# A change to a kernel

A Trainium2 kernel in raw Bass. Each change is traced through the code before it is run; then its result is given, and at the end why.

## The inputs

From the reference program:

~~~python
D_MODEL = 1024
BATCH = 1
SEQ = 256
DEPTH = 2
N_MIXERS = 2
N_RWKV_LAYERS = (DEPTH + 1) // 2
N_ATTN_LAYERS = DEPTH // 2
RMS_EPS = 1e-6
N_MOD = 6
RWKV_HEAD = 64
RWKV_HEADS = D_MODEL // RWKV_HEAD
D_DECAY_LORA = 64
D_AAA_LORA = 64
D_GATE_LORA = 128
RWKV_GN_EPS = 64e-5
N_DIRS = 2
N_SHIFT_MIX = 6
ATTN_GROUPS = ((128, 1), (512, 4), (2048, 16))
N_GROUPS = len(ATTN_GROUPS)
ATTN_HEADS = 8
ATTN_HEAD_DIM = D_MODEL // ATTN_HEADS
QKV_WIDTH = N_GROUPS * 3 * ATTN_HEADS * ATTN_HEAD_DIM
Q_BLOCK = 64
NEG_INF = -1e30
N_EXPERT_GROUPS = 4
EXPERTS_PER_GROUP = 8
TOP_K_INNER = 2
D_EXPERT = D_MODEL // 4
PLE_DIM = 256
HEAD_DIM = 64
DIFF_HEADS = 4
DSA_HEADS = 8
IDX_HEADS = 8
IDX_DIM = 64
TOPK_MAX = 256
N_GROUPS_2 = 4
TOP_K_IN_GROUP = 2
D_EXPERT_2 = 256
ROPE_THETA = 500000.0
ROT_DIM = HEAD_DIM // 4
Q_BLOCK_2 = 128
LN_EPS = 1e-5
NEG_INF_2 = -1e30
ALPHA = (2 * DEPTH) ** 0.25
BETA = (8 * DEPTH) ** -0.25
DIFF_WIDTH = DIFF_HEADS * 2 * HEAD_DIM
def setup_inputs(seed=0):
    out = dict(first_inputs(seed))
    for name, value in second_inputs(seed + 1).items():
        if name != "x":
            out[name + "_2"] = value
    return out
def setup_inputs(seed=0):
    import zlib
    import numpy as np
    out = dict(_drawn_inputs(seed))
    spreads = {}
    factors = {'norm_tm_g': 3.221,
     'rw_ln_w': 4.915,
     'rw_ln_b': 5.738,
     'moe_router_g_b': 4.126,
     'moe_router_e_b': 4.551,
     'diff_subln_g_2': 8.0,
     'ln1_g_2': 3.022,
     'ln1_b_2': 2.935,
     'b_route_group_2': 8.0,
     'b_route_expert_2': 6.328,
     'ln2_g_2': 3.303,
     'ln2_b_2': 3.112}
    for name, (base, spread) in spreads.items():
        noise = np.random.default_rng([zlib.crc32(name.encode()), seed]).standard_normal(out[name].shape)
        drawn = base * np.exp(spread * noise) if base else spread * noise
        out[name] = __import__('jax').numpy.asarray(drawn.astype(out[name].dtype))
    for name, factor in factors.items():
        out[name] = (out[name] * factor).astype(out[name].dtype)
    return out
~~~

## The kernel

This version passes the check below. Parts that the changes do not touch are left out, as marked.

~~~python
import math
from contextlib import ExitStack
import numpy as np
import concourse.bass as bass
from concourse import mybir
F32 = mybir.dt.float32
I32 = mybir.dt.int32
ALU = mybir.AluOpType
ACT = mybir.ActivationFunctionType
X = mybir.AxisListType.X
MUL, ADD, SUB, MAX = ALU.mult, ALU.add, ALU.subtract, ALU.max
P = 128
T, D = 256, 1024
TILES = T // P
K8 = D // P
DEPTH = 2
SLOTS, SLOT = 12, 2048
HALF = 512
HEADS, HN = 16, 64
CH = 64
RMS_EPS, GN_EPS, LN_EPS = 1e-6, 64e-5, 1e-5
GROUPS = ((128, 1), (512, 4), (2048, 16))
AH, ADH = 8, 128
# ... lines 24 to 30 stand in the diff
TOPK = min(256, T // 4)
ROT = 16
THETA = 500000.0
ALPHA = (2 * DEPTH) ** 0.25
BIG = 1e30
class Signal:
    def __init__(self, sem):
        self.sem, self.base = sem, 0
    def at(self, n):
        return self.base + n
    def close(self, n):
        self.base += n
class Chain:
    def __init__(self, sem):
        self.sem, self.n = sem, 0
    def mark(self, ins):
        self.n += 1
        ins.then_inc(self.sem, 1)
    def link(self, eng, ins):
        self.mark(ins)
        eng.wait_ge(self.sem, self.n)
class Carver:
    def __init__(self, buf, width, start=0):
        self.buf, self.width, self.at = buf, width, start
    def take(self, n):
        assert self.at + n <= self.width, (self.at + n, self.width)
        v = self.buf[:, self.at:self.at + n]
        self.at += n
        return v
# ... lines 60 to 79 stand in the diff
        if i == 0:
            for j in range(3):
                plan.append((f"rkv{j}", jobs(a["rw_w_rkv"][0, j], wide(D))))
            plan.append(("scratch", []))
            plan.append(("rwo", jobs(a["rw_w_o"][0], wide(D))))
# ... lines 85 to 89 left out
    for i in range(DEPTH):
        spans = [(0, D), (D, D), (2 * D, D), (3 * D, SEG["ga"] - 3 * D), (SEG["ga"], D), (SEG["gb"], D)]
        plan.append((f"win{i}", jobs(a["w_in_2"][i], spans)))
        plan.append(("scratch", []))
        plan.append((f"wbd{i}", jobs(a["w_branch_diff_2"][i], wide(D))))
# ... lines 95 to 101 stand in the diff
    k = Core()
    k.nc, k.a = nc, a
    def sb(name, shape, dt=F32):
        return ctx.enter_context(nc.sbuf_tensor(name, shape, dt))
    k.arena = sb("arena", [P, SLOTS * SLOT])
# ... lines 107 to 109 left out
    k.xT = sb("x_features", [P, K8, T])
# ... lines 111 to 113 left out
    k.ident = sb("identity", [P, P])
# ... lines 115 to 118 left out
    k.ps = ctx.enter_context(nc.psum_tensor("ps", [P, 8, HALF], F32))
    def sem(name):
        return ctx.enter_context(nc.semaphore(name))
    k.landed = [sem(f"slot_landed{s}") for s in range(SLOTS)]
    k.used = sem("units_used")
    k.vec_chain = Chain(sem("vector_chain"))
    k.act_chain = Chain(sem("scalar_chain"))
    k.pool_chain = Chain(sem("gpsimd_chain"))
# ... lines 127 to 133 stand in the diff
        if name == "scratch":
            k.stops.append(n)
            continue
# ... lines 137 to 142 stand in the diff
    for n in range(k.issued, min(upto, len(k.plan))):
        src = k.plan[n]
        size = int(np.prod(src.shape[1:]))
        at = (n % SLOTS) * SLOT
# ... lines 147 to 149 left out
        if n >= SLOTS:
            sp.wait_ge(k.used, n - SLOTS + 1)
        sp.dma_start(dst, src).then_inc(k.landed[n % SLOTS], 16)
    k.issued = max(k.issued, min(upto, len(k.plan)))
def ahead(k, sp, end):
    stop = min([s for s in k.stops if s >= end], default=len(k.plan))
    issue(k, sp, end)
    issue(k, sp, min(end + SLOTS, stop))
def landed(k, pe, n):
# ... lines 159 to 176 stand in the diff
                                   w[:, kk, c0:c0 + n], start=(s == 0), stop=(s == rows - 1))
        mm.then_inc(k.used, 1)
def project_features(k, pe, n0, xT, rows, set_):
    for u in range(rows // 2):
        landed(k, pe, n0 + u)
        w = unit(k, n0 + u, D)
        for kk in range(2):
# ... lines 184 to 188 left out
        mm.then_inc(k.used, 1)
def setup_phase(k):
# ... lines 191 to 202 left out
    with k.nc.Block() as block:
        @block.sync
        def _(sp):
            sp.dma_start(k.x[:, :, :], a["x"].rearrange("b (t p) d -> p (b t) d", p=P)).then_inc(k.small_landed.sem, 16)
            sp.dma_start(pos, a["positions_2"].rearrange("b (t p) -> p (b t)", p=P),
                         allow_slow_non_contiguous=True).then_inc(k.small_landed.sem, 16)
            ahead(k, sp, 0)
        @block.gpsimd
        def _(pool):
            link = lambda ins: k.pool_chain.link(pool, ins)
            link(pool.memset(k.ident[:, :], 0.0))
            link(pool.affine_select(out=k.ident[:, :], in_=k.ident[:, :], pattern=[[-1, P]], compare_op=ALU.not_equal,
                                    fill=1.0, base=0, channel_multiplier=1))
        @block.vector
        def _(vec):
# ... lines 218 to 232 left out
            vec.sem_inc(k.vec_done.sem, 1)
# ... lines 234 to 237 left out
        def _(act):
            link = lambda ins: k.act_chain.link(act, ins)
            act.wait_ge(k.vec_done.sem, k.vec_done.at(1))
            link(act.activation(k.sin[:, :, :], red, ACT.Sin))
            link(act.activation(ang, red, ACT.Sin, scale=0.5))
            act.sem_inc(k.act_done.sem, 1)
# ... lines 244 to 246 left out
def ada_phase(k, i):
    a = k.a
    n0 = k.starts[f"ada{i}"]
    c = Carver(k.region, k.region_w)
    ccol, silu = c.take(K8), c.take(K8)
# ... lines 252 to 254 left out
    ones = c.take(P)
# ... lines 256 to 261 left out
    with k.nc.Block() as block:
        @block.sync
        def _(sp):
            ahead(k, sp, n0 + 24)
        @block.scalar
        def _(act):
# ... lines 268 to 270 left out
            act.activation(silu, ccol, ACT.Silu).then_inc(k.act_done.sem, 1)
            act.wait_ge(k.pe_done.sem, k.pe_done.at(1))
            act.activation(k.gate_row[:, :, :], k.ps[:, 1:5, :].rearrange("p (g h) n -> p g (h n)", g=2),
                           ACT.Copy).then_inc(k.act_done.sem, 1)
        @block.tensor
        def _(pe):
            pe.wait_ge(k.act_done.sem, k.act_done.at(1))
            for j in range(6):
                for u in range(4):
                    landed(k, pe, n0 + 4 * j + u)
                    w = unit(k, n0 + 4 * j + u, D)
                    for kk in range(2):
                        s = 2 * u + kk
                        for f in range(K8):
                            mm = pe.matmul(k.ps[:, 0, j * K8 + f:j * K8 + f + 1], w[:, kk, f:D:K8], silu[:, s:s + 1],
                                           start=(j == 0 and s == 0 and f == 0), stop=(s == K8 - 1),
                                           skip_group_check=True)
                    mm.then_inc(k.used, 1)
# ... lines 289 to 294 left out
            mm.then_inc(k.pe_done.sem, 1)
        @block.vector
        def _(vec):
# ... lines 298 to 308 left out
            vec.sem_inc(k.vec_done.sem, 1)
# ... lines 310 to 313 left out
def transposes(k, pe, src, rows, bank0, cols=None):
# ... lines 315 to 319 left out
def to_features_phase(k, src, dst, rows, end, norm=None, copy_out=None):
# ... lines 321 to 326 left out
        def _(sp):
            ahead(k, sp, end)
        if norm is not None:
            @block.scalar
            def _(act):
                act.wait_ge(k.vec_done.sem, k.vec_done.at(1))
                act.activation(rms, rms, ACT.Sqrt).then_inc(k.act_done.sem, 1)
        @block.tensor
        def _(pe):
            if norm is not None:
                pe.wait_ge(k.vec_done.sem, k.vec_done.at(2))
            transposes(k, pe, src if norm is None else xn, rows, 0).then_inc(k.pe_done.sem, 1)
# ... lines 339 to 367 left out
    n0 = k.starts[name]
    with k.nc.Block() as block:
        @block.sync
        def _(sp):
            ahead(k, sp, n0 + 4)
        @block.tensor
        def _(pe):
            project_tokens(k, pe, n0, xT, K8, D, 0)
        @block.vector
        def _(vec):
            link = lambda ins: k.vec_chain.link(vec, ins)
            used_up(k, vec, n0 + 4)
            add_gated(k, vec, link, which, k.region[:, 0:TILES * D])
# ... lines 381 to 385 left out
def v3(ap, a, n):
    return ap.rearrange("p (a n) -> p a n", a=a)
# ... lines 388 to 393 left out
    b.end = c.at
# ... lines 395 to 397 left out
    n0 = k.starts["rkv0"]
# ... lines 399 to 413 left out
        def _(sp):
            ahead(k, sp, n0 + 12)
# ... lines 416 to 477 left out
def rwkv_mix_phase(k, b):
# ... lines 479 to 485 left out
    cum, ein, eneg, ex, eh, lw, ar, kd, bd, kk, rt, bt, kt, bh, kh = (full() for _ in range(15))
# ... lines 487 to 507 left out
    rows = [a["rw_w0"][0, 0], a["rw_a0"][0, 0], a["rw_w0"][0, 1], a["rw_a0"][0, 1], a["rw_k_k"][0], a["rw_k_a"][0],
            a["rw_r_k"][0].rearrange("h n -> (h n)"), a["rw_ln_w"][0], a["rw_ln_b"][0]]
# ... lines 510 to 529 left out
    with k.nc.Block() as block:
        @block.sync
        def _(sp):
            for dst, src in small:
                sp.dma_start(dst, src).then_inc(k.small_landed.sem, 16)
# ... lines 535 to 697 left out
        def _(vec):
# ... lines 699 to 714 left out
            for n, (q, z) in enumerate(batches):
                fs = slice(q * FS, (q + 1) * FS)
                r_, k_, v_ = (t[:, :, fs] for t in (b.r, b.k, b.v))
                if z == 0:
# ... lines 719 to 721 left out
                    vec.sem_inc(k.vec_done.sem, 1)
# ... lines 723 to 756 left out
                for step in range(1, TILE_STEPS, 2):
                    for tile in range(TILES):
# ... lines 759 to 768 left out
                        elif step == 3:
# ... lines 770 to 778 left out
                            flat = inv[:, tile].rearrange("p o w n -> p (o w) n")
# ... lines 780 to 854 left out
    for sig in turn_tile:
        sig.close(len(batches) * TILE_STEPS)
    return og
def route_phase(k, i, end):
    a = k.a
# ... lines 860 to 871 stand in the diff
    sel, oh1, oh2, s8, e2 = (v3(c.take(TILES * PER_GROUP), TILES, PER_GROUP) for _ in range(5))
    cols = v3(c.take(8 * TILES), 8, TILES)
    m0, mm, pg, m1, m2, ex, w1, w2 = (cols[:, j, :] for j in range(8))
# ... lines 875 to 891 left out
    with k.nc.Block() as block:
        @block.sync
        def _(sp):
            for dst, src in small:
                sp.dma_start(dst, src).then_inc(k.small_landed.sem, 16)
            ahead(k, sp, end)
        @block.tensor
        def _(pe):
            pe.wait_ge(k.small_landed.sem, k.small_landed.at(n_small))
            for tile in range(TILES):
                for s in range(K8):
# ... lines 903 to 932 stand in the diff
            def first_best(values, best, onehot, scratch, n):
                link(vec.tensor_reduce(best, values, X, MAX))
                link(vec.tensor_tensor(scratch, values, last(best, n), ALU.is_equal))
                link(vec.tensor_tensor(scratch, scratch, v3(k.desc[:, 0:n], 1, n).to_broadcast([P, TILES, n]), MUL))
                link(vec.tensor_reduce(mm, scratch, X, MAX))
                link(vec.tensor_tensor(onehot, scratch, last(mm, n), ALU.is_equal))
            vec.wait_ge(k.pe_done.sem, k.pe_done.at(1))
# ... lines 940 to 944 left out
            vec.sem_inc(k.vec_done.sem, 1)
# ... lines 946 to 952 left out
            vec.sem_inc(k.vec_done.sem, 1)
            vec.wait_ge(k.act_done.sem, k.act_done.at(1))
            link(vec.tensor_reduce(pg, eg, X, ADD))
            link(vec.reciprocal(pg, pg))
            vec.wait_ge(k.act_done.sem, k.act_done.at(2))
            link(vec.tensor_scalar(w1, ex, 1.0, None, ADD))
# ... lines 959 to 978 stand in the diff
    wg, wu, wd = ((a["moe_w_gate"], a["moe_w_up"], a["moe_w_down"]) if i < DEPTH else
                  (a["w_exp_gate_2"], a["w_exp_up_2"], a["w_exp_down_2"]))
    wg = wg[j].rearrange("g e (p k) f -> (g e) p (k f)", k=K8)
# ... lines 982 to 1086 stand in the diff
        @block.vector
        def _(vec):
            link = lambda ins: k.vec_chain.link(vec, ins)
            add_gated(k, vec, link, 1, k.region[:, 0:TILES * D])
def qkv_phase(k, b):
    n0 = k.starts["qkv"]
# ... lines 1093 to 1096 left out
    jobs = [(g, j) for g in range(len(GROUPS)) for j in range(3)]
    with k.nc.Block() as block:
        @block.sync
        def _(sp):
            ahead(k, sp, n0 + 4 * len(jobs))
# ... lines 1102 to 1111 left out
        def _(act):
            for n, (g, j) in enumerate(jobs):
                used_up(k, act, n0 + 4 * (n + 1))
                src = bank(k, 4 * (n % 2), 4)
                dst = (b.q[:, g], b.k[:, g], b.v[:, g])[j]
                act.activation(dst, v3(src, dst.shape[1], dst.shape[2]), ACT.Copy,
                               scale=ADH ** -0.5 if j == 0 else 1.0).then_inc(k.act_done.sem, 1)
    k.act_done.close(len(jobs))
def dilated_phase(k, b):
# ... lines 1121 to 1132 left out
    def turn(eng, tile, h, done):
        if h * STEPS + done:
            eng.wait_ge(turn_tile[tile].sem, turn_tile[tile].at(h * STEPS + done))
    with k.nc.Block() as block:
        @block.gpsimd
        def _(pool):
            k.pool_chain.link(pool, pool.iota(diff, pattern=[[-P, TILES], [1, T]], base=0, channel_multiplier=-1))
            pool.sem_inc(k.pool_done.sem, 1)
# ... lines 1141 to 1166 left out
        def _(act):
            for h in range(AH):
# ... lines 1169 to 1172 left out
                for tile in range(TILES):
                    turn(act, tile, h, 4)
                    act.activation(pT[:, tile].rearrange("p g n -> p (g n)"), bank(k, 4 * tile + 2, 2)[:, 0:G * T],
                                   ACT.Copy).then_inc(turn_tile[tile].sem, 1)
        @block.vector
        def _(vec):
            link = lambda ins: k.vec_chain.link(vec, ins)
            mark = k.vec_chain.mark
            vec.wait_ge(k.pool_done.sem, k.pool_done.at(1))
# ... lines 1182 to 1209 left out
    for sig in turn_tile:
        sig.close(AH * STEPS)
def rms_rows_phase(k, gain):
# ... lines 1213 to 1215 left out
    with k.nc.Block() as block:
        @block.sync
        def _(sp):
            sp.dma_start(row, gain.partition_broadcast(P)).then_inc(k.small_landed.sem, 16)
        @block.scalar
        def _(act):
            act.wait_ge(k.vec_done.sem, k.vec_done.at(1))
            act.activation(ss, ss, ACT.Sqrt).then_inc(k.act_done.sem, 1)
        @block.vector
        def _(vec):
# ... lines 1226 to 1229 left out
            vec.sem_inc(k.vec_done.sem, 1)
# ... lines 1231 to 1245 left out
        def _(sp):
            sp.dma_start(row, gain.partition_broadcast(P)).then_inc(k.small_landed.sem, 16)
            sp.dma_start(off, bias.partition_broadcast(P)).then_inc(k.small_landed.sem, 16)
            ahead(k, sp, n_used)
        @block.scalar
        def _(act):
            act.wait_ge(k.vec_done.sem, k.vec_done.at(1))
            act.activation(var, var, ACT.Sqrt).then_inc(k.act_done.sem, 1)
# ... lines 1254 to 1291 left out
    b.end = c.at
    return b
def w_in_phase(k, b, i):
    n0 = k.starts[f"win{i}"]
    spans = [(0, D), (D, D), (2 * D, D), (3 * D, SEG["ga"] - 3 * D), (SEG["ga"], D), (SEG["gb"], D)]
    with k.nc.Block() as block:
        @block.sync
        def _(sp):
            ahead(k, sp, n0 + 4 * len(spans))
        @block.tensor
        def _(pe):
            for n, (c0, width) in enumerate(spans):
                if n >= 2:
                    pe.wait_ge(k.act_done.sem, k.act_done.at(n - 1))
                project_tokens(k, pe, n0 + 4 * n, k.xT, K8, width, n % 2)
# ... lines 1307 to 1327 left out
        def _(sp):
            sp.dma_start(lp.rearrange("p j n -> p (j n)"),
                         k.a["diff_lambda_2"][i].rearrange("j n -> (j n)").partition_broadcast(P)).then_inc(k.small_landed.sem, 16)
# ... lines 1331 to 1382 left out
def pair_attention_phase(k, b, i):
# ... lines 1384 to 1395 left out
    def turn(eng, tile, unit_, done):
        n = IDX + unit_ * STEPS + done
        eng.wait_ge(turn_tile[tile].sem, turn_tile[tile].at(n))
    def end(ins, tile):
# ... lines 1400 to 1402 left out
    with k.nc.Block() as block:
        @block.gpsimd
        def _(pool):
            k.pool_chain.link(pool, pool.memset(causal, 0.0))
            for tile in range(TILES):
                k.pool_chain.link(pool, pool.affine_select(out=causal[:, tile], in_=causal[:, tile], pattern=[[-1, T]],
                                                           compare_op=ALU.is_ge, fill=-BIG, base=tile * P,
                                                           channel_multiplier=1))
            pool.sem_inc(k.pool_done.sem, 1)
        @block.tensor
        def _(pe):
            for tile in range(TILES):
                for hd in range(SH):
                    par, pair = hd % 2, hd // 2
# ... lines 1417 to 1421 left out
            for u in range(DH + SH // 2):
# ... lines 1423 to 1437 left out
                for tile in range(TILES):
                    turn(pe, tile, u, 6)
                    for w in range(1 if u < DH else 2):
                        width = P if u < DH else HN
                        c0 = SEG["dv"] + u * P if u < DH else SEG["sv"] + ((u - DH) * 2 + w) * HN
# ... lines 1443 to 1447 left out
        def _(act):
# ... lines 1449 to 1452 left out
            for u in range(DH + SH // 2):
                for tile in range(TILES):
# ... lines 1455 to 1459 left out
                    act.sem_inc(turn_tile[tile].sem, 1)
# ... lines 1461 to 1466 left out
        def _(vec):
# ... lines 1468 to 1470 left out
            vec.wait_ge(k.pool_done.sem, k.pool_done.at(1))
            for tile in range(TILES):
# ... lines 1473 to 1487 left out
                vec.sem_inc(turn_tile[tile].sem, 1)
            for u in range(DH + SH // 2):
# ... lines 1490 to 1496 left out
                for tile in range(TILES):
# ... lines 1498 to 1505 left out
                    else:
                        vec.sem_inc(turn_tile[tile].sem, 1)
# ... lines 1508 to 1516 left out
    for sig in turn_tile:
        sig.close(IDX + (DH + SH // 2) * STEPS)
def subnorm_phase(k, b, i, end):
# ... lines 1520 to 1525 left out
    with k.nc.Block() as block:
        @block.sync
        def _(sp):
            sp.dma_start(gain, k.a["diff_subln_g_2"][i].partition_broadcast(P)).then_inc(k.small_landed.sem, 16)
            ahead(k, sp, end)
        @block.scalar
        def _(act):
            act.wait_ge(k.vec_done.sem, k.vec_done.at(1))
            act.activation(rms, rms, ACT.Sqrt).then_inc(k.act_done.sem, 1)
        @block.vector
        def _(vec):
# ... lines 1537 to 1540 left out
            vec.sem_inc(k.vec_done.sem, 1)
# ... lines 1542 to 1546 left out
            link(vec.tensor_tensor(y, y, v3(gain, 1, P).to_broadcast([P, TILES * DH, P]), MUL))
    k.small_landed.close(16)
    k.vec_done.close(1)
# ... lines 1550 to 1556 stand in the diff
            ahead(k, sp, end)
# ... lines 1558 to 1564 stand in the diff
    b = second_buffers(k)
    w_in_phase(k, b, i)
    rotary_phase(k, b, i)
# ... lines 1568 to 1585 left out
    n0 = k.starts[f"wout{i}"]
    with k.nc.Block() as block:
        @block.sync
        def _(sp):
            ahead(k, sp, n0 + 4)
        @block.tensor
        def _(pe):
            project_tokens(k, pe, n0, mergedT, K8, D, 0)
# ... lines 1594 to 1596 left out
    ple = v3(c.take(TILES * D), TILES, D)
# ... lines 1598 to 1600 left out
        def _(sp):
            sp.dma_start(p_tok, a["p_2"][i, 0].rearrange("(t p) d -> p t d", p=P)).then_inc(k.small_landed.sem, 16)
        @block.vector
        def _(vec):
            vec.wait_ge(k.small_landed.sem, k.small_landed.at(16))
    k.small_landed.close(16)
    to_features_phase(k, p_tok, pT, 2, k.starts[f"pleg{i}"])
    def embed(block, first, end):
        @block.scalar
        def _(act):
            used_up(k, act, first)
            act.activation(ple, v3(bank(k, 0, 4), TILES, D), ACT.Sigmoid).then_inc(k.act_done.sem, 1)
        @block.vector
        def _(vec):
            vec.wait_ge(k.act_done.sem, k.act_done.at(1))
            used_up(k, vec, end)
            k.vec_chain.link(vec, vec.tensor_tensor(ple, ple, v3(bank(k, 4, 4), TILES, D), MUL))
# ... lines 1618 to 1622 left out
def build(nc, a, out, upto=None):
    with ExitStack() as ctx:
# ... lines 1625 to 1628 left out
        for i in range(DEPTH):
            phase(f"ada{i}", lambda i=i: ada_phase(k, i))
            first = "rkv0" if i == 0 else "qkv"
# ... lines 1632 to 1668 left out
            def _(sp):
                sp.dma_start(out.rearrange("b (t p) d -> p (b t) d", p=P), src[:, :, :]).then_inc(k.stored.sem, 16)
                sp.wait_ge(k.stored.sem, k.stored.at(16))
# ... lines 1672 to 1686 left out
~~~

## The check

Each version is built for the chip and then run in the instruction-level simulator with its race detector on. The run must end, and the outputs must be finite and agree with the reference within bounds. A version can fail by a data race, a semaphore race, a deadlock, NaN or inf, wrong values, a read of memory that it has not written, or a refusal by the build. The simulator fills memory that was never written with NaN and refuses most reads of bytes that still belong to an earlier tile.

## Change 1, to the kernel above

~~~diff
--- before.py
+++ after.py
@@ -24,7 +24,10 @@
 N_GROUPS, PER_GROUP = 4, 8
 EXPERTS = N_GROUPS * PER_GROUP
 F = 256
-UNROLL = 4
+PAIRS = EXPERTS // 2
+CAP = P // 2
+UNROLL = 2
+FAR = 1e4
 SEG = dict(dq=0, dk=512, dv=1024, sq=1536, sk=2048, sv=2560, iq=3072, ik=3584, iw=3648, ga=3656, gb=4680)
 W_IN = 5704
 DH, SH = 4, 8
@@ -60,20 +63,20 @@
 class Core:
     pass
 def plan_streams(a):
-    def jobs(w, spans):
+    def jobs(w, spans, per=2):
         rows = w.shape[0] // P
         v = w.rearrange("(p k) n -> p k n", k=rows)
-        return [v[:, 2 * u:2 * u + 2, c0:c0 + n] for c0, n in spans for u in range(rows // 2)]
+        return [v[:, per * u:per * (u + 1), c0:c0 + n] for c0, n in spans for u in range(rows // per)]
     def wide(n):
         return [(c, min(D, n - c)) for c in range(0, n, D)]
     def moe(i, gate, up, down):
         g = gate[i].rearrange("g e (p k) f -> (g e) p (k f)", k=K8)
         u = up[i].rearrange("g e (p k) f -> (g e) p (k f)", k=K8)
         d = down[i].rearrange("g e (p j) n -> (g e) p (j n)", j=2)
-        order = [g[0], u[0]]
-        for e in range(EXPERTS - 1):
-            order += [g[e + 1], u[e + 1], d[e]]
-        return order + [d[EXPERTS - 1]]
+        order = [g[0], u[0], g[1], u[1]]
+        for e in range(0, EXPERTS - 2, 2):
+            order += [g[e + 2], u[e + 2], g[e + 3], u[e + 3], d[e], d[e + 1]]
+        return order + [d[EXPERTS - 2], d[EXPERTS - 1]]
     plan = []
     for i in range(DEPTH):
         plan.append((f"ada{i}", jobs(a["ada_w"][i], wide(6 * D))))
@@ -95,7 +98,7 @@
         plan.append((f"wbs{i}", jobs(a["w_branch_dsa_2"][i], wide(D))))
         plan.append((f"wout{i}", jobs(a["w_out_2"][i], wide(D))))
         plan.append((f"pleg{i}", jobs(a["w_ple_gate_2"][i], wide(D))))
-        plan.append((f"ple{i}", jobs(a["w_ple_2"][i], wide(D))))
+        plan.append((f"ple{i}", jobs(a["w_ple_2"][i], wide(D), per=1)))
         plan.append((f"moe{DEPTH + i}", moe(i, a["w_exp_gate_2"], a["w_exp_up_2"], a["w_exp_down_2"])))
     return plan
 def make_core(nc, ctx, a):
@@ -127,7 +130,11 @@
     k.small_landed, k.stored = Signal(sem("small_landed")), Signal(sem("stored"))
     k.pe_done, k.vec_done = Signal(sem("pe_done")), Signal(sem("vec_done"))
     k.act_done, k.pool_done = Signal(sem("act_done")), Signal(sem("pool_done"))
-    k.pass_mid = Signal(sem("product_done"))
+    for name in ("slots_built", "gated_built", "gathered", "tokens_half0", "tokens_half1", "turned", "hidden_moved",
+                 "gated_moved", "silu_ready", "hidden_ready", "out_half", "out_moved0", "out_moved1"):
+        k.__dict__[name] = Signal(sem(name))
+    k.over_landed = [sem(f"overflow_landed{i}") for i in range(2 * DEPTH)]
+    k.over_turn = [sem(f"overflow_turn{i}") for i in range(2 * DEPTH)]
     k.turn_joint, k.turn_tile0, k.turn_tile1 = (Signal(sem(f"turn_{n}")) for n in ("joint", "tile0", "tile1"))
     k.plan, k.starts, k.stops, n = [], {}, [], 0
     for name, units in plan_streams(a):
@@ -137,6 +144,7 @@
         k.starts[name] = n
         k.plan += units
         n += len(units)
+        assert n % 2 == 0, "gate and up projections take neighbouring slots"
     k.issued = 0
     return k
 def issue(k, sp, upto):
@@ -159,18 +167,18 @@
     pe.wait_ge(k.landed[n % SLOTS], 16 * (n // SLOTS + 1))
 def used_up(k, eng, n):
     eng.wait_ge(k.used, n)
-def unit(k, n, width):
+def unit(k, n, width, per=2):
     at = (n % SLOTS) * SLOT
-    return k.arena[:, at:at + 2 * width].rearrange("p (k n) -> p k n", k=2)
+    return k.arena[:, at:at + per * width].rearrange("p (k n) -> p k n", k=per)
 def bank(k, b, n=1):
     return k.ps[:, b:b + n, :].rearrange("p b n -> p (b n)")
-def project_tokens(k, pe, n0, xT, rows, width, set_):
+def project_tokens(k, pe, n0, xT, rows, width, set_, per=2):
     halves = [(0, min(HALF, width))] + ([(HALF, width - HALF)] if width > HALF else [])
-    for u in range(rows // 2):
+    for u in range(rows // per):
         landed(k, pe, n0 + u)
-        w = unit(k, n0 + u, width)
-        for kk in range(2):
-            s = 2 * u + kk
+        w = unit(k, n0 + u, width, per)
+        for kk in range(per):
+            s = per * u + kk
             for tile in range(TILES):
                 for h, (c0, n) in enumerate(halves):
                     mm = pe.matmul(k.ps[:, set_ * 4 + tile * 2 + h, 0:n], xT[:, s, tile * P:(tile + 1) * P],
@@ -860,12 +868,19 @@
     first = i < DEPTH
     NR = N_GROUPS + EXPERTS
     c = Carver(k.region, k.region_w)
-    k.gates_bc = c.take(EXPERTS * T).rearrange("p (e t) -> p e t", e=EXPERTS)
+    k.key, k.gate = (c.take(TILES * EXPERTS).rearrange("p (q t w) -> p q t w", q=PAIRS, t=TILES) for _ in range(2))
+    k.over = v3(c.take(TILES * EXPERTS), EXPERTS, TILES)
+    k.count = c.take(1).bitcast(I32)
+    k.slot_ids = c.take(CAP)
+    k.xm = c.take(TILES * D).rearrange("p (t s m) -> p t s m", t=TILES, s=K8)
     k.moe_end = c.at
+    before, ones = c.take(P), c.take(P)
+    chosen, rank = (v3(c.take(TILES * EXPERTS), TILES, EXPERTS) for _ in range(2))
+    peak = c.take(1)
+    ids = c.take(CAP).bitcast(I32)
     rw = v3(c.take(K8 * NR), K8, NR)
     rb = c.take(NR)
     lg = v3(c.take(TILES * NR), TILES, NR)
-    gT = c.take(T)
     gates = c.take(TILES * EXPERTS).rearrange("p (t g e) -> p t g e", t=TILES, g=N_GROUPS)
     tmp4 = c.take(TILES * EXPERTS).rearrange("p (t g e) -> p t g e", t=TILES, g=N_GROUPS)
     ohg, eg, s4 = (v3(c.take(TILES * N_GROUPS), TILES, N_GROUPS) for _ in range(3))
@@ -903,30 +918,37 @@
                     mm_ = pe.matmul(k.ps[:, tile, 0:NR], k.xT[:, s, tile * P:(tile + 1) * P], rw[:, s],
                                     start=(s == 0), stop=(s == K8 - 1))
             mm_.then_inc(k.pe_done.sem, 1)
+            if first:
+                for tile in range(TILES):
+                    for s in range(K8):
+                        mm_ = pe.transpose(k.ps[:, 4 + 2 * tile + s // 4, (s % 4) * P:(s % 4 + 1) * P],
+                                           k.xT[:, s, tile * P:(tile + 1) * P], k.ident[:, :])
+                mm_.then_inc(k.pe_done.sem, 1)
             pe.wait_ge(k.vec_done.sem, k.vec_done.at(3))
-            for tile in range(TILES):
-                mm_ = pe.transpose(k.ps[0:EXPERTS, 2, tile * P:(tile + 1) * P],
-                                   gates[:, tile].rearrange("p g e -> p (g e)"), k.ident[:, :])
+            pe.wait_ge(k.pool_done.sem, k.pool_done.at(1))
+            for n, terms in enumerate((((before, 0),), ((ones, 0), (before, 1)), ((ones, 0), (ones, 1)))):
+                for m, (w, tile) in enumerate(terms):
+                    mm_ = pe.matmul(k.ps[:, 3, n * EXPERTS:(n + 1) * EXPERTS], w, chosen[:, tile], start=(m == 0),
+                                    stop=(m == len(terms) - 1))
             mm_.then_inc(k.pe_done.sem, 1)
-            pe.wait_ge(k.vec_done.sem, k.vec_done.at(4))
-            for r in range(EXPERTS // 8):
-                if r >= 2:
-                    pe.wait_ge(k.act_done.sem, k.act_done.at(1 + r))
-                for e in range(8):
-                    mm_ = pe.matmul(k.ps[:, 4 * (r % 2) + e // 2, (e % 2) * T:(e % 2 + 1) * T],
-                                    k.ident[0:EXPERTS, r * 8 + e:r * 8 + e + 1].to_broadcast([EXPERTS, P]),
-                                    gT[0:EXPERTS, :], start=True, stop=True)
-                mm_.then_inc(k.pe_done.sem, 1)
         @block.scalar
         def _(act):
             act.wait_ge(k.vec_done.sem, k.vec_done.at(1))
             act.activation(eg, eg, ACT.Exp).then_inc(k.act_done.sem, 1)
             act.wait_ge(k.vec_done.sem, k.vec_done.at(2))
             act.activation(ex, ex, ACT.Exp).then_inc(k.act_done.sem, 1)
-            for r in range(EXPERTS // 8):
-                act.wait_ge(k.pe_done.sem, k.pe_done.at(3 + r))
-                act.activation(k.gates_bc[:, r * 8:(r + 1) * 8, :], v3(bank(k, 4 * (r % 2), 4), 8, T),
-                               ACT.Copy).then_inc(k.act_done.sem, 1)
+            if first:
+                act.wait_ge(k.pe_done.sem, k.pe_done.at(2))
+                act.activation(k.xm.rearrange("p t s m -> p (t s m)"), bank(k, 4, 4), ACT.Copy).then_inc(k.act_done.sem, 1)
+        @block.gpsimd
+        def _(pool):
+            link = lambda ins: k.pool_chain.link(pool, ins)
+            link(pool.memset(ones, 1.0))
+            link(pool.memset(before, 1.0))
+            link(pool.affine_select(out=before, in_=before, pattern=[[1, P]], compare_op=ALU.is_ge, fill=0.0, base=-1,
+                                    channel_multiplier=-1))
+            link(pool.iota(ids, pattern=[[1, CAP]], base=0, channel_multiplier=0))
+            pool.sem_inc(k.pool_done.sem, 1)
         @block.vector
         def _(vec):
             link = lambda ins: k.vec_chain.link(vec, ins)
@@ -959,20 +981,37 @@
             link(vec.reciprocal(w1, w1))
             link(vec.tensor_tensor(w1, w1, pg, MUL))
             link(vec.tensor_tensor(w2, w1, ex, MUL))
+            group = ohg.rearrange("p t (g a) -> p t g a", a=1)
+            link(vec.tensor_tensor(s8, oh1, oh2, ADD))
+            for tile in range(TILES):
+                link(vec.tensor_tensor(v3(chosen[:, tile], N_GROUPS, PER_GROUP), group[:, tile].to_broadcast([P, N_GROUPS, PER_GROUP]),
+                                       s8[:, tile:tile + 1].to_broadcast([P, N_GROUPS, PER_GROUP]), MUL))
+            vec.sem_inc(k.vec_done.sem, 1)
             link(vec.tensor_tensor(oh1, oh1, last(w1, PER_GROUP), MUL))
             link(vec.tensor_tensor(oh2, oh2, last(w2, PER_GROUP), MUL))
             link(vec.tensor_tensor(oh1, oh1, oh2, ADD))
             for tile in range(TILES):
-                link(vec.tensor_tensor(gates[:, tile], ohg[:, tile].rearrange("p (g a) -> p g a", a=1).to_broadcast([P, N_GROUPS, PER_GROUP]),
+                link(vec.tensor_tensor(gates[:, tile], group[:, tile].to_broadcast([P, N_GROUPS, PER_GROUP]),
                                        oh1[:, tile:tile + 1].to_broadcast([P, N_GROUPS, PER_GROUP]), MUL))
-            vec.sem_inc(k.vec_done.sem, 1)
-            vec.wait_ge(k.pe_done.sem, k.pe_done.at(2))
-            link(vec.tensor_copy(gT[0:EXPERTS, :], k.ps[0:EXPERTS, 2, 0:T]))
-            vec.sem_inc(k.vec_done.sem, 1)
+            flat = gates.rearrange("p t g e -> p t (g e)")
+            paired = lambda ap: ap.rearrange("p t (q w) -> p q t w", w=2)
+            link(vec.tensor_copy(k.gate, paired(flat)))
+            vec.wait_ge(k.pool_done.sem, k.pool_done.at(1))
+            link(vec.tensor_copy(k.slot_ids, ids))
+            n = 3 if first else 2
+            vec.wait_ge(k.pe_done.sem, k.pe_done.at(n))
+            link(vec.tensor_copy(rank, v3(k.ps[:, 3, 0:TILES * EXPERTS], TILES, EXPERTS)))
+            link(vec.tensor_reduce(peak, k.ps[:, 3, TILES * EXPERTS:(TILES + 1) * EXPERTS], X, MAX))
+            link(vec.tensor_copy(k.count, peak))
+            link(vec.scalar_tensor_tensor(out=k.over.rearrange("p e t -> p t e"), in0=rank, scalar=float(CAP), in1=flat,
+                                          op0=ALU.is_ge, op1=MUL))
+            link(vec.tensor_scalar(chosen, chosen, -FAR, FAR, MUL, ADD))
+            link(vec.tensor_tensor(k.key, paired(rank), paired(chosen), ADD))
     k.small_landed.close(n_small)
-    k.pe_done.close(2 + EXPERTS // 8)
-    k.vec_done.close(4)
-    k.act_done.close(2 + EXPERTS // 8)
+    k.pe_done.close(3 if first else 2)
+    k.vec_done.close(3)
+    k.act_done.close(3 if first else 2)
+    k.pool_done.close(1)
 def experts_phase(k, i):
     a = k.a
     j = i % DEPTH
@@ -982,105 +1021,236 @@
     wu = wu[j].rearrange("g e (p k) f -> (g e) p (k f)", k=K8)
     wd = wd[j].rearrange("g e (p r) n -> (g e) p (r n)", r=2)
     n0 = k.starts[f"moe{i}"]
-    passes = (EXPERTS - UNROLL) // UNROLL
+    passes = (PAIRS - UNROLL) // UNROLL
     c = Carver(k.region, k.region_w, k.moe_end)
-    act_out = c.take(2 * 2 * T).rearrange("p (b r t) -> p b r t", b=2, r=2)
-    hid = c.take(2 * 2 * T).rearrange("p (b r t) -> p b r t", b=2, r=2)
     zeros = c.take(HALF)
-    up_at = lambda e: 3 * e - 1 if e else 0
-    down_at = lambda e: min(3 * e + 4, 3 * EXPERTS - 1)
+    slots, gated = (c.take(TILES * P).rearrange("p (t w n) -> p t w n", t=TILES, w=2) for _ in range(2))
+    gatedT = v3(c.take(2 * T), 2, T)
+    xe = v3(c.take(K8 * P), K8, P)
+    silu_out, hid = c.take(F), c.take(F)
+    hidT = v3(c.take(2 * P), 2, P)
+    out = c.take(D)
+    over_w = v3(c.take(3 * SLOT), 3, SLOT)
+    over_silu, over_hid, over_hidT = (v3(c.take(TILES * F), TILES, F) for _ in range(3))
+    landed_, turn_ = k.over_landed[i], k.over_turn[i]
+    OVER_STEPS = 7
+    gate_at = lambda q: 6 * q - 2 if q else 0
+    down_at = lambda q: min(6 * q + 8, 3 * EXPERTS - 2)
     assert k.issued >= n0 + SLOTS, "the first units are loaded ahead"
-    def slot(n):
+    def slot(n, width=1):
         at = ((n0 + n) % SLOTS) * SLOT
-        return k.arena[:, at:at + SLOT]
+        return k.arena[:, at:at + width * SLOT]
     def wait_slot(eng, n, p):
         eng.wait_ge(k.landed[(n0 + n) % SLOTS], 16 * ((n0 + n) // SLOTS + 1) + 16 * p)
+    def wait_pair(eng, sig, q, p):
+        eng.wait_ge(sig.sem, sig.at(q + 1) + UNROLL * p)
+    def column(v, q, p):
+        one = v[:, q] if isinstance(p, int) else v[:, bass.ds(p * UNROLL + q, 1)].rearrange("p a t w -> p (a t) w")
+        return one.rearrange("p t (w n) -> p t w n", n=1).to_broadcast([P, TILES, 2, CAP])
+    def overflow(eng, body):
+        count = eng.value_load(k.count[0:1, 0:1], min_val=0, max_val=T)
+        with eng.If(count > CAP):
+            with eng.Fori(0, EXPERTS) as e:
+                body(e)
     with k.nc.Block() as block:
         @block.sync
         def _(sp):
+            def general(e):
+                sp.wait_ge(turn_, OVER_STEPS * e)
+                for m, w in enumerate((wg, wu, wd)):
+                    sp.dma_start(over_w[:, m], w[bass.ds(e, 1)].rearrange("a p n -> p (a n)")).then_inc(landed_, 16)
             def load(n, p, src):
                 sp.wait_ge(k.used, n0 + n + 1 - SLOTS + SLOTS * p)
                 sp.dma_start(slot(n), src).then_inc(k.landed[(n0 + n) % SLOTS], 16)
-            issue(k, sp, n0 + 2 + SLOTS)
+            overflow(sp, general)
+            issue(k, sp, n0 + 4 + SLOTS)
             with sp.Fori(1, passes) as p:
                 for s in range(UNROLL):
-                    one = lambda w, e: w[bass.ds(p * UNROLL + e, 1)].rearrange("a p n -> p (a n)")
-                    load(2 + 3 * s, p, one(wg, s + 1))
-                    load(3 + 3 * s, p, one(wu, s + 1))
-                    load(4 + 3 * s, p, one(wd, s))
-            k.issued = n0 + 2 + SLOTS * passes
+                    one = lambda w, e: w[bass.ds(p * 2 * UNROLL + e, 1)].rearrange("a p n -> p (a n)")
+                    for e in range(2):
+                        load(gate_at(s + 1) + 2 * e, p, one(wg, 2 * s + 2 + e))
+                        load(gate_at(s + 1) + 2 * e + 1, p, one(wu, 2 * s + 2 + e))
+                    for e in range(2):
+                        load(down_at(s) + e, p, one(wd, 2 * s + e))
+            k.issued = n0 + 4 + SLOTS * passes
             ahead(k, sp, n0 + 3 * EXPERTS)
         @block.tensor
         def _(pe):
-            def first_layer(s, p):
+            def general(e):
+                pe.wait_ge(landed_, 48 * e + 48)
+                pe.wait_ge(turn_, OVER_STEPS * e)
                 for m in range(2):
-                    n = up_at(s) + m
-                    wait_slot(pe, n, p)
-                    w = slot(n).rearrange("p (k f) -> p k f", k=K8)
+                    w = v3(over_w[:, m], K8, F)
+                    for tile in range(TILES):
+                        for s in range(K8):
+                            mm = pe.matmul(k.ps[:, 4 + m, tile * F:(tile + 1) * F], k.xT[:, s, tile * P:(tile + 1) * P],
+                                           w[:, s], start=(s == 0), stop=(s == K8 - 1))
+                mm.then_inc(turn_, 1)
+                pe.wait_ge(turn_, OVER_STEPS * e + 4)
+                for tile in range(TILES):
                     for r in range(2):
-                        for q in range(K8):
-                            mm = pe.matmul(k.ps[:, 4 + 2 * (s % 2) + m, r * T:(r + 1) * T], w[:, q, r:F:2], k.xT[:, q, :],
-                                           start=(q == 0), stop=(q == K8 - 1))
-                    mm.then_inc(k.used, 1)
-            def second_layer(s, p):
-                n = down_at(s)
-                wait_slot(pe, n, p)
-                pe.wait_ge(k.vec_done.sem, k.vec_done.at(s + 1) + UNROLL * p)
-                w = v3(slot(n), 2, D)
+                        mm = pe.transpose(k.ps[:, 6, r * T + tile * P:r * T + (tile + 1) * P], over_hid[:, tile, r:F:2],
+                                          k.ident[:, :])
+                mm.then_inc(turn_, 1)
+                pe.wait_ge(turn_, OVER_STEPS * e + 6)
+                w = v3(over_w[:, 2], 2, D)
                 for r in range(2):
                     for tile in range(TILES):
                         for h in range(2):
-                            mm = pe.matmul(k.ps[:, 2 * tile + h, :], hid[:, s % 2, r, tile * P:(tile + 1) * P],
-                                           w[:, r, h * HALF:(h + 1) * HALF], start=False, stop=True,
+                            mm = pe.matmul(k.ps[:, 2 * tile + h, :], over_hidT[:, r, tile * P:(tile + 1) * P],
+                                           w[:, r, h * HALF:(h + 1) * HALF], start=False, stop=True, skip_group_check=True)
+                mm.then_inc(turn_, 1)
+            def gather(q, p):
+                wait_pair(pe, k.slots_built, q, p)
+                for s in range(K8):
+                    for tile in range(TILES):
+                        tokens = k.xm[:, tile, s] if i < DEPTH else k.x[:, tile, s:D:K8]
+                        mm = pe.matmul(k.ps[:, 4 + s // 4, (s % 4) * P:(s % 4 + 1) * P], tokens,
+                                       slots[:, tile].rearrange("p w n -> p (w n)"), start=(tile == 0), stop=(tile == 1))
+                mm.then_inc(k.gathered.sem, 1)
+            def turn(q, p, hidden, slots_):
+                if hidden:
+                    wait_pair(pe, k.hidden_ready, q, p)
+                    for r in range(2):
+                        mm = pe.transpose(k.ps[:, 7, r * P:(r + 1) * P], hid[:, r:F:2], k.ident[:, :])
+                if slots_:
+                    wait_pair(pe, k.gated_built, q + 1, p)
+                    if q >= 0:
+                        wait_pair(pe, k.gated_moved, q, p)
+                    for tile in range(TILES):
+                        mm = pe.transpose(k.ps[:, 7, T + tile * P:T + (tile + 1) * P],
+                                          gated[:, tile].rearrange("p w n -> p (w n)"), k.ident[:, :])
+                mm.then_inc(k.turned.sem, 1)
+            def first_layer(q, p):
+                wait_pair(pe, k.tokens_half0, q, p)
+                wait_pair(pe, k.tokens_half1, q, p)
+                for m in range(4):
+                    wait_slot(pe, gate_at(q) + m, p)
+                for s in range(K8):
+                    for e in range(2):
+                        w = v3(slot(gate_at(q) + 2 * e, 2), 2, SLOT)[:, :, s * F:(s + 1) * F]
+                        mm = pe.matmul(v3(k.ps[e * CAP:(e + 1) * CAP, 6, :], 2, F), xe[:, s, e * CAP:(e + 1) * CAP], w,
+                                       start=(s == 0), stop=(s == K8 - 1), skip_group_check=True)
+                        if s == K8 - 1:
+                            mm.then_inc(k.used, 2)
+            def second_layer(q, p):
+                wait_pair(pe, k.hidden_moved, q, p)
+                for m in range(2):
+                    wait_slot(pe, down_at(q) + m, p)
+                for h in range(2):
+                    for r in range(2):
+                        for e in range(2):
+                            w = v3(slot(down_at(q) + e), 2, D)
+                            mm = pe.matmul(k.ps[e * CAP:(e + 1) * CAP, 4 + h, :], hidT[:, r, e * CAP:(e + 1) * CAP],
+                                           w[:, r, h * HALF:(h + 1) * HALF], start=(r == 0), stop=(r == 1),
                                            skip_group_check=True)
-                mm.then_inc(k.used, 1)
+                            if h and r:
+                                mm.then_inc(k.used, 1)
+                    if h == 0:
+                        mm.then_inc(k.out_half.sem, 1)
+            def scatter(q, p):
+                for h, moved in enumerate((k.out_moved0, k.out_moved1)):
+                    wait_pair(pe, moved, q, p)
+                    for tile in range(TILES):
+                        pe.matmul(k.ps[:, 2 * tile + h, :], gatedT[:, q % 2, tile * P:(tile + 1) * P],
+                                  out[:, h * HALF:(h + 1) * HALF], start=False, stop=True, skip_group_check=True)
             pe.wait_ge(k.pool_done.sem, k.pool_done.at(1))
             for b in range(4):
                 pe.matmul(k.ps[:, b, :], zeros[:, 0:P], zeros, start=True, stop=True)
+            overflow(pe, general)
+            gather(0, 0)
+            turn(-1, 0, False, True)
             first_layer(0, 0)
+            def pair(q, p, more):
+                if more:
+                    gather(q + 1, p)
+                turn(q, p, True, more)
+                if more:
+                    first_layer(q + 1, p)
+                second_layer(q, p)
+                scatter(q, p)
             with pe.Fori(0, passes) as p:
                 for s in range(UNROLL):
-                    first_layer(s + 1, p)
-                    second_layer(s, p)
-            for e in range(EXPERTS - UNROLL, EXPERTS):
-                if e + 1 < EXPERTS:
-                    first_layer(e + 1, 0)
-                second_layer(e, 0)
+                    pair(s, p, True)
+            for q in range(PAIRS - UNROLL, PAIRS):
+                pair(q, 0, q + 1 < PAIRS)
+            pe.transpose(k.ps[:, 7, 0:P], k.ident[:, :], k.ident[:, :]).then_inc(k.pe_done.sem, 1)
         @block.scalar
         def _(act):
-            def silu(s, p):
-                act.wait_ge(k.used, n0 + up_after(s) + SLOTS * p)
-                act.activation(act_out[:, s % 2], v3(k.ps[:, 4 + 2 * (s % 2), :], 2, T),
-                               ACT.Silu).then_inc(k.act_done.sem, 1)
-            up_after = lambda s: up_at(s) + 2
-            silu(0, 0)
+            def general(e):
+                act.wait_ge(turn_, OVER_STEPS * e + 1)
+                act.activation(over_silu, v3(k.ps[:, 4, :], TILES, F), ACT.Silu).then_inc(turn_, 1)
+            def move_tokens(q, p):
+                wait_pair(act, k.gathered, q, p)
+                act.activation(xe[:, 0:4].rearrange("p s n -> p (s n)"), k.ps[:, 4, :], ACT.Copy).then_inc(k.tokens_half0.sem, 1)
+            def move_gated(q, p):
+                wait_pair(act, k.turned, q, p)
+                act.activation(gatedT[:, q % 2], k.ps[:, 7, T:2 * T], ACT.Copy).then_inc(k.gated_moved.sem, 1)
+            def pair(q, p, more):
+                act.wait_ge(k.used, n0 + gate_at(q) + 4 + SLOTS * p)
+                act.activation(silu_out, k.ps[:, 6, 0:F], ACT.Silu).then_inc(k.silu_ready.sem, 1)
+                if more:
+                    move_tokens(q + 1, p)
+                    move_gated(q + 1, p)
+                wait_pair(act, k.out_half, q, p)
+                act.activation(out[:, 0:HALF], k.ps[:, 4, :], ACT.Copy).then_inc(k.out_moved0.sem, 1)
+            overflow(act, general)
+            move_tokens(0, 0)
+            move_gated(0, 0)
             with act.Fori(0, passes) as p:
                 for s in range(UNROLL):
-                    silu(s + 1, p)
-            for e in range(EXPERTS - UNROLL, EXPERTS - 1):
-                silu(e + 1, 0)
+                    pair(s, p, True)
+            for q in range(PAIRS - UNROLL, PAIRS):
+                pair(q, 0, q + 1 < PAIRS)
         @block.vector
         def _(vec):
-            def gated(s, p):
-                vec.wait_ge(k.act_done.sem, k.act_done.at(s + 1) + UNROLL * p)
-                vec.tensor_tensor(hid[:, s % 2], v3(k.ps[:, 5 + 2 * (s % 2), :], 2, T), act_out[:, s % 2],
-                                  MUL).then_inc(k.pass_mid.sem, 1)
-                vec.wait_ge(k.pass_mid.sem, k.pass_mid.at(s + 1) + UNROLL * p)
-                gate = k.gates_bc[:, bass.ds(p * UNROLL + s, 1), :] if not isinstance(p, int) else k.gates_bc[:, s:s + 1, :]
-                vec.tensor_tensor(hid[:, s % 2], hid[:, s % 2], gate.to_broadcast([P, 2, T]),
-                                  MUL).then_inc(k.vec_done.sem, 1)
+            def general(e):
+                vec.wait_ge(turn_, OVER_STEPS * e + 2)
+                vec.tensor_tensor(over_hid, v3(k.ps[:, 5, :], TILES, F), over_silu, MUL).then_inc(turn_, 1)
+                vec.wait_ge(turn_, OVER_STEPS * e + 3)
+                gate = k.over[:, bass.ds(e, 1)].rearrange("p a (t n) -> p (a t) n", n=1)
+                vec.tensor_tensor(over_hid, over_hid, gate.to_broadcast([P, TILES, F]), MUL).then_inc(turn_, 1)
+                vec.wait_ge(turn_, OVER_STEPS * e + 5)
+                vec.tensor_copy(over_hidT, v3(k.ps[:, 6, :], 2, T)).then_inc(turn_, 1)
+            def build(q, p):
+                ids = k.slot_ids.rearrange("p (a b n) -> p a b n", a=1, b=1).to_broadcast([P, TILES, 2, CAP])
+                vec.tensor_tensor(slots, ids, column(k.key, q, p), ALU.is_equal).then_inc(k.slots_built.sem, 1)
+                wait_pair(vec, k.slots_built, q, p)
+                vec.tensor_tensor(gated, slots, column(k.gate, q, p), MUL).then_inc(k.gated_built.sem, 1)
+            def move_tokens(q, p):
+                wait_pair(vec, k.gathered, q, p)
+                vec.tensor_copy(xe[:, 4:8].rearrange("p s n -> p (s n)"), k.ps[:, 5, :]).then_inc(k.tokens_half1.sem, 1)
+            def pair(q, p, left):
+                wait_pair(vec, k.silu_ready, q, p)
+                vec.tensor_tensor(hid, k.ps[:, 6, F:2 * F], silu_out, MUL).then_inc(k.hidden_ready.sem, 1)
+                if left > 1:
+                    move_tokens(q + 1, p)
+                wait_pair(vec, k.turned, q + 1, p)
+                vec.tensor_copy(hidT.rearrange("p r n -> p (r n)"), k.ps[:, 7, 0:T]).then_inc(k.hidden_moved.sem, 1)
+                if left > 2:
+                    build(q + 2, p)
+                vec.wait_ge(k.used, n0 + down_at(q) + 2 + SLOTS * p)
+                vec.tensor_copy(out[:, HALF:D], k.ps[:, 5, :]).then_inc(k.out_moved1.sem, 1)
+            overflow(vec, general)
+            build(0, 0)
+            move_tokens(0, 0)
+            wait_pair(vec, k.turned, 0, 0)
+            build(1, 0)
             with vec.Fori(0, passes) as p:
                 for s in range(UNROLL):
-                    gated(s, p)
-            for e in range(EXPERTS - UNROLL, EXPERTS):
-                gated(e, 0)
+                    pair(s, p, 3)
+            for q in range(PAIRS - UNROLL, PAIRS):
+                pair(q, 0, PAIRS - q)
+            vec.wait_ge(k.pe_done.sem, k.pe_done.at(1))
         @block.gpsimd
         def _(pool):
             k.pool_chain.link(pool, pool.memset(zeros, 0.0))
             pool.sem_inc(k.pool_done.sem, 1)
-    k.act_done.close(EXPERTS)
-    k.vec_done.close(EXPERTS)
-    k.pass_mid.close(EXPERTS)
+    for sig in (k.slots_built, k.gated_built, k.gathered, k.tokens_half0, k.tokens_half1, k.hidden_moved, k.gated_moved,
+                k.silu_ready, k.hidden_ready, k.out_half, k.out_moved0, k.out_moved1):
+        sig.close(PAIRS)
+    k.turned.close(PAIRS + 1)
+    k.pe_done.close(1)
     k.pool_done.close(1)
 def moe_residual_phase(k, i):
     with k.nc.Block() as block:
@@ -1550,7 +1720,8 @@
     k.act_done.close(1)
 def two_products_phase(k, names, lhs, rows, finish):
     n0, n1 = (k.starts[n] for n in names)
-    end = n1 + rows[1] // 2
+    per = min(2, rows[1] // 2)
+    end = n1 + rows[1] // per
     with k.nc.Block() as block:
         @block.sync
         def _(sp):
@@ -1558,7 +1729,7 @@
         @block.tensor
         def _(pe):
             project_tokens(k, pe, n0, lhs[0], rows[0], D, 0)
-            project_tokens(k, pe, n1, lhs[1], rows[1], D, 1)
+            project_tokens(k, pe, n1, lhs[1], rows[1], D, 1, per)
         finish(block, n1, end)
 def second_layer_phases(k, i):
     a = k.a
~~~

### Trace

1. Hunks in order.
- Constants: `PAIRS` 16, `CAP` 64, `UNROLL` 2, `FAR`.
- `jobs` gains `per`; the `moe` order goes by pairs, 96 units.
- `ple{i}` becomes two units of one row.
- Thirteen new Signals, `over_landed` and `over_turn` (four each); `pass_mid` removed.
- An even-count assert; `unit` and `project_tokens` take `per`.
- `route_phase` buffers: `k.key`, `k.gate`, `k.over`, `k.count`, `k.slot_ids`, `k.xm`, `before`, `ones`, `chosen`, `rank`.
- `route_phase` engines: transposes into banks 4 to 7, rank matmuls into bank 3, a gpsimd block, new closes.
- `experts_phase`: an `overflow` branch, then gather (banks 4, 5), first layer (6), turn (7), second layer (4, 5), scatter (0 to 3).
- `two_products_phase`: `per` and `end`.

2. Plan indices. `gate_at(0)` is 0, `gate_at(1)` is 4, `down_at(0)` is 8, matching g0 u0 g1 u1 g2 u2 g3 u3 d0 d1. `down_at(14)` is 92, `down_at(15)` is min(98, 94) = 94. `passes` is 7. The sync engine issues units up to 15, then passes 1 to 6 load units 4 + 12p to 15 + 12p, ending at 87; `k.issued` is n0 + 88. At p = 1, s = 0 unit 16 takes `wg[6]`, and the plan's group for e = 4 starts at unit 16 with g[6]. The assert keeps n0 even, so `slot(n, 2)` never wraps past slot 11. For `ple`, rows 2 gives `per` 1 and `end` n1 + 2.

3. `k.used`. PE runs first_layer(0), first_layer(1), second_layer(0): +4, +4, +2, giving 4, 8, 10, in plan order. Vector waits for `down_at(0) + 2` = 10. Scalar waits for `gate_at(q) + 4`: 4, 8, 14, all values the counter takes. The load of unit 16 waits for n0 + 5, while `then_inc(k.used, 2)` takes the counter 2, 4, 6, 8. The wait is met at 6, later than needed, and by the one incrementing engine; slot 16 mod 12 held unit 4, whose last reader posts that increment.

4. `route_phase` counts. `pe_done` is 1 (logits), 2 (transposes, if `first`), then the rank; closes match. The transposes write banks 4 to 7 while vector reads banks 0 and 1. Scalar copies `k.xm` after `pe_done.at(2)`. The `-FAR` overwrite of `chosen` follows `pe_done.at(n)`, after the matmuls that read it. In bank 3 each group finishes before the next `start`, which clears bits only. `before` keeps 1 where column − partition − 1 ≥ 0, so the rank counts earlier tokens. `k.count` is the largest load, an exact integer.

5. Bank 7 in the prologue. `turn(-1, ...)` increments `turned` to 1; scalar `move_gated(0)` reads columns 256 to 511 of bank 7 at `turned` ≥ 1. The next PE write is turn(0), which writes hidden columns after `hidden_ready` ≥ 1. That follows `silu_ready`, posted by a later scalar instruction than `move_gated(0)`, and the slot half waits on `gated_moved` ≥ 1 explicitly. The conflict suspected here is held off through the silu.

6. Bank 7 in the loop. turn(0) takes `turned` to 2. Scalar in pair(0) runs `move_gated(q + 1, p)`: `wait_pair(act, k.turned, 1, p)` waits for 2, then reads `k.ps[:, 7, T:2 * T]`. Vector in pair(0) runs `wait_pair(vec, k.turned, q + 1, p)`, also 2, then `tensor_copy` from `k.ps[:, 7, 0:T]`. Is either read ordered after the other? Before the copy vector waits on `silu_ready`, `gathered` and `turned`; none follows `gated_moved`. Before its read scalar waits on `used`, `gathered` and `turned`; none follows `hidden_moved`. One increment releases both, on all 128 partitions of one bank. The Trainium skill, PSUM — Partial Sum Buffer, states that ScalarE and VectorE on one bank and quadrant collide even read against read and at disjoint columns. The two reads are unordered for q = 0 to 14; at q = 15 `more` is false and scalar skips it.

7. Bank 6. Scalar reads columns 0 to 255 for the silu, and vector reads 256 to 511 only after `silu_ready`. first_layer(q + 1) follows turn(q), which waited for `hidden_ready`. Accumulation: e = 0 writes partitions 0 to 63 and e = 1 partitions 64 to 127, different quadrants, which that page calls independent groups. Each output is 512 fp32, one bank.

8. Banks 4 and 5. gather(q + 1) fills both; scalar reads 4, vector reads 5, and first_layer waits for both halves before second_layer rewrites them. `out_half` releases the scalar read of bank 4 while PE writes bank 5. At h = 0 the condition `h and r` is false, so that matmul carries one increment only. scatter waits on `out_moved0` and `out_moved1`, so the next gather finds both banks read.

9. SBUF reuse. build(q + 2) rewrites `slots` and `gated` after `turned` ≥ q + 2, which follows gather(q + 1) in matmul completion order and covers the transposes of `gated`. In the prologue `wait_pair(vec, k.turned, 0, 0)` does this for build(1). `out` is rewritten in pair(q + 1) after increments from matmuls later than scatter(q). `gatedT[:, q % 2]` alternates correctly because `UNROLL` is 2. `builds` total 2 + 14 = 16, as closed.

10. Overflow branch. 512 picks over 32 experts average 16; with the router biases scaled up, a load above 64 is possible, and the inputs decide it. When taken, `turn_` counts seven steps an expert. Bank 4 is read at 7e + 1 and bank 5 at 7e + 2, in sequence. The first gather afterwards writes bank 4 behind PE's waits at 7e + 6. The first `first_layer` writes bank 6 likewise. The sync load for e waits for 7e, the last reader of `over_w`. Each layer has its own semaphores, so no base is needed.

11. Space and build. In `experts_phase` the carve is about 2500 words of routing state plus 512 + 1024 + 512 + 1024 + 512 + 256 + 1024 + 6144 + 1536 = 12544, near 15,000 words. The old version held 8192 + 2560. The line setting `k.region_w` is left out, so the assert in `take` cannot be checked. On `value_load` and `If` on four engines the Trainium skill does not say.

12. Weighing. Counts, indices and buffer reuse close. The one fault the printed lines show is step 6: scalar and vector reading bank 7 on the same value of `turned`, unordered on every schedule from pair 0 of the first expert layer. A refusal for region space would come earlier but rests on an unseen line. The forecast is a PSUM bank conflict, first between `move_gated(1)` and the `hidT` copy.

Verdict before the run: it fails with a data race (chance of passing: 27 in 100).

### Result

The version failed with a data race.

~~~text
PsumBankConflict: PSUM bank conflict (core 0): Activation READ(ps) and the earlier DVE READ(ps) both use PSUM bank 7, partitions 0-31, and nothing orders them: the earlier instruction is DVE instruction #916 and engine Activation is only synchronized with DVE instructions through #914.
Prior Instruction I-6833 : DVE TensorCopy wait:S[turned]>=R[DVE_tmp_6828] out=[dt.float32@region_set+5377:[[21248, 128], [1, 256]]] in=[dt.float32@ps_set+3584:[[4096, 128], [1, 256]]]  update:S[hidden_moved]++1
Current Instruction I-6733 : ACT Activation wait:S[turned]>=R[Activation_tmp_6728] out=[dt.float32@region_set+3585:[[21248, 128], [1, 256]]] in=[dt.float32@ps_set+3840:[[4096, 128], [1, 256]], 0, 1, 0] func=ActivationFunctionType.Copy  update:S[gated_moved]++1
~~~

## Trying a fix

Step 6 found this: in the message the DVE copy from offset 3584 posts `hidden_moved`, and the Activation read from 3840, into `gatedT[:, 1]` at 3585, is `move_gated(1)`. Both are in bank 7. The `hidT` copy needs a wait on `gated_moved` wherever a next pair exists.

~~~diff
--- before.py
+++ after.py
@@ -1227,4 +1227,6 @@
                     move_tokens(q + 1, p)
                 wait_pair(vec, k.turned, q + 1, p)
+                if left > 1:
+                    wait_pair(vec, k.gated_moved, q + 1, p)
                 vec.tensor_copy(hidT.rearrange("p r n -> p (r n)"), k.ps[:, 7, 0:T]).then_inc(k.hidden_moved.sem, 1)
                 if left > 2:
~~~

The copy in pair q now waits for `gated_moved` at q + 2, which `move_gated(q + 1)` posts without needing `hidden_moved` of pair q, so no cycle arises. The next scalar read follows turn(q + 1), behind PE's `hidden_moved` wait. The last pair skips the wait, as scalar skips that move. Counts and space stay the same. The remaining risk is a later fault that this early stop hid, for instance in the overflow branch or the values. Chance of passing: 77 in 100.

The patched version passed the check.

The run confirms the cause and the order that the wait on `gated_moved` adds; the patched version was not run on a chip. The patch cures the fault: two reads that may not overlap now have a fixed order, and the rest of the change stays. A wait on `hidden_moved` of pair q before `move_gated(q + 1, p)` is another place to mend. Whether the run entered the overflow branch stays open.

## Why change 1 failed

The deciding rule is from the Trainium skill, PSUM — Partial Sum Buffer: ScalarE and VectorE collide on one bank and quadrant, read against read included. By that page a chip raises `PSUM_COLLISION` and readers mostly get wrong data when the reads overlap; a chip was not run. Before the change, scalar's silu read banks 4 and 6 and vector's product banks 5 and 7, and vector waited on `act_done` first.

The trace in hindsight. The forecast of the first version was right: step 6 decided it, with the pair that the message names.

Step 11 miscounts. The term 1024 for `slots` and `gated` is 2 × 256 = 512, so "= 12544" is 12032. The routing state is 64 × 3 + 1 + 64 + 2048 = 2305, which makes 14337 in all. The message settles the space doubt, since it shows a region row of 21248 words, and that run also shows that the build accepts `value_load` and `If`.

Step 4's "vector reads banks 0 and 1" rested on left-out lines. Step 3's "later than needed" is wrong: the increment to 6 is the one that the last reader of unit 4 posts, so the wait is met just when the slot is free. The patched version passed with its counts and carve unchanged.

To carry over. Where two engines access one PSUM bank on a shared quadrant, reads included, check what orders one access after the other; a semaphore value that releases both does not. Disjoint columns do not separate them; one engine (for two reads), a wait between them, or different banks or quadrants does.
